# A change to a kernel

A Trainium2 kernel in Tile. Each change is traced through the code before it is run; then its result is given, and at the end why.

## The inputs

From the reference program:

~~~python
D_MODEL = 1024
BATCH = 1
SEQ = 512
DEPTH = 2
DEC_BATCH = 1
DEC_SEQ = 32
PAST_LEN = 512
CHUNK = 64
N_META = 16
D_MIX = D_MODEL
HD_ATT = 64
D_ATT = D_MIX // 2
H_ATT = D_ATT // HD_ATT
IDX_HEADS = 8
IDX_DIM = 64
TOPK_MAX = 256
HD_ML = 128
D_ML = D_MIX - D_ATT
H_ML = D_ML // HD_ML
CONV_W = 4
ROPE_THETA = 10000.0
Q_BLOCK = 16
EPS = 1e-6
SPLITS = (D_ATT, D_ATT, D_ATT, D_ATT, IDX_HEADS * IDX_DIM, IDX_DIM, IDX_HEADS,
          D_ML, D_ML, D_ML, D_ML, H_ML, H_ML)
D_IN = sum(SPLITS)
kernel_name = "hybrid_dsa_mlstm_stream_step"
_drawn_inputs = setup_inputs
def setup_inputs(seed: int = 0) -> dict:
    key = jax.random.key(seed)
    ks = jax.random.split(key, 24)
    nrm = jax.random.normal
    f32 = jnp.float32
    return {
        "x_prompt": nrm(ks[0], (BATCH, SEQ, D_MODEL), f32),
        "x_sample": nrm(ks[1], (DEC_BATCH, DEC_SEQ, D_MODEL), f32),
        "cache_k": nrm(ks[2], (DEPTH, DEC_BATCH, PAST_LEN, H_ATT, HD_ATT), f32),
        "cache_v": nrm(ks[3], (DEPTH, DEC_BATCH, PAST_LEN, H_ATT, HD_ATT), f32),
        "cache_kidx": nrm(ks[4], (DEPTH, DEC_BATCH, PAST_LEN, IDX_DIM), f32),
        "state_C": 0.5 * nrm(ks[5], (DEPTH, DEC_BATCH, H_ML, HD_ML, HD_ML), f32),
        "state_n": 0.5 * nrm(ks[6], (DEPTH, DEC_BATCH, H_ML, HD_ML), f32),
        "state_m": nrm(ks[7], (DEPTH, DEC_BATCH, H_ML), f32),
        "state_conv": nrm(ks[8], (DEPTH, DEC_BATCH, CONV_W - 1, D_ML), f32),
        "meta": nrm(ks[9], (N_META, D_MODEL), f32),
        "norm_g": 1.0 + 0.02 * nrm(ks[10], (DEPTH, D_MODEL), f32),
        "w_in": nrm(ks[11], (DEPTH, D_MODEL, D_IN), f32) * D_MODEL ** -0.5,
        "q_norm_g": 1.0 + 0.02 * nrm(ks[12], (DEPTH, HD_ATT), f32),
        "k_norm_g": 1.0 + 0.02 * nrm(ks[13], (DEPTH, HD_ATT), f32),
        "conv_w": nrm(ks[14], (DEPTH, CONV_W, D_ML), f32) * CONV_W ** -0.5,
        "conv_b": 0.02 * nrm(ks[15], (DEPTH, D_ML), f32),
        "wq_m": nrm(ks[16], (DEPTH, H_ML, HD_ML, HD_ML), f32) * HD_ML ** -0.5,
        "wk_m": nrm(ks[17], (DEPTH, H_ML, HD_ML, HD_ML), f32) * HD_ML ** -0.5,
        "b_igate": 0.1 * nrm(ks[18], (DEPTH, H_ML), f32),
        "b_fgate": jnp.linspace(3.0, 6.0, H_ML, dtype=f32)[None, :] + 0.1 * nrm(ks[19], (DEPTH, H_ML), f32),
        "head_norm_g": 1.0 + 0.02 * nrm(ks[20], (DEPTH, D_ML), f32),
        "skip": 1.0 + 0.02 * nrm(ks[21], (DEPTH, D_ML), f32),
        "w_out": nrm(ks[22], (DEPTH, D_MIX, D_MODEL), f32) * D_MIX ** -0.5,
    }
def setup_inputs(seed=0):
    import zlib
    import numpy as np
    out = dict(_drawn_inputs(seed))
    spreads = {}
    factors = {'state_n': 3.348, 'q_norm_g': 8.0, 'k_norm_g': 2.743, 'head_norm_g': 8.0, 'skip': 6.807}
    for name, (base, spread) in spreads.items():
        noise = np.random.default_rng([zlib.crc32(name.encode()), seed]).standard_normal(out[name].shape)
        drawn = base * np.exp(spread * noise) if base else spread * noise
        out[name] = jnp.asarray(drawn.astype(out[name].dtype))
    for name, factor in factors.items():
        out[name] = (out[name] * factor).astype(out[name].dtype)
    return out
~~~

## The kernel

This version passes the check below. Parts that the changes do not touch are left out, as marked.

~~~python
from contextlib import ExitStack
import numpy as np
import concourse.bacc as _bacc
import concourse.bass as bass
import concourse.tile as tile
from concourse import mybir
F32 = mybir.dt.float32
F32R = mybir.dt.float32r
BF = mybir.dt.bfloat16
I32 = mybir.dt.int32
AF = mybir.ActivationFunctionType
OP = mybir.AluOpType
P = 128
DEPTH = 2
DM = 1024
KT = DM // P
NTOK = 560
NS, NMETA, SEQ, PAST = 32, 16, 512, 512
EPS = 1e-6
NEG = -3.0e38
MASKED = -1.0e30
ROWS = [P, P, P, P, NS + NMETA]
COL = [48, 176, 304, 432, 0]
ORDER = [4, 0, 1, 2, 3]
HALVES = [(0, 304, [4, 0, 1]), (304, 560, [2, 3])]
SEGS = [(0, 32), (32, 48), (48, 176), (176, 304), (304, 432), (432, 560)]
NKEYS = [144, 272, 400, 528, 560]
XKEYS = [208, 336, 464, 560]
XROWS = [P, P, P, 96]
IDX_SCALE = 64 ** -0.5 * 8 ** -0.5
def _pieces():
    r = lambda a, b: np.arange(a, b)
    ps = [("KI", np.concatenate([r(2560, 2624), np.tile(r(4684, 4688), 8), r(4680, 4684), r(2624, 2632)]))]
    f = lambda n, o: [(f"{n}{i}", r(o + P * i, o + P * i + P)) for i in range(4)]
    qi, u, q, k, om, z, g = f("I", 2048), f("U", 2632), f("Q", 0), f("K", 512), f("O", 3656), f("Z", 4168), f("G", 1536)
    t = lambda n, o: [(f"{n}0", r(o, o + 256)), (f"{n}1", r(o + 256, o + 512))]
    ps += qi + u + t("M", 3144) + [k[0], q[0], k[1], q[1]] + t("V", 1024)
    return ps + om + [k[2], q[2]] + z + [k[3], q[3]] + g
PIECES = _pieces()
WIDTH = {n: len(c) for n, c in PIECES}
WIDTH.update({f"Y{i}": P for i in range(8)})
WORDER = [n for n, _ in PIECES] + [f"Y{i}" for i in range(8)]
WOFF = {}
_o = 0
for _n in WORDER:
    WOFF[_n] = _o
    _o += KT * WIDTH[_n]
WTOT = _o
def body(ctx, tc, nc, d):
    bufs = dict(wraw=3, whi=5, wlo=5, tok=10, at=10, m2=11, fr=3, fx=2, lg=4, gt=3, pt=3, cnp=2, sm=8, smn=6,
                smk=8, sta=6, pmx=2, pmt=2, m8=2)
    pool = ctx.enter_context(tc.tile_pool(name="sb", bufs=1))
    pp = ctx.enter_context(tc.tile_pool(name="ps", bufs=1, space=bass.MemoryType.PSUM))
    dr = ctx.enter_context(tc.tile_pool(name="dr", bufs=1, space=bass.MemoryType.DRAM))
    pbufs = dict(pj=2, sc=2, tp=2, pv=2)
    cnt = {}
    def T(tag, shape, dt=F32, name=None):
        cnt[tag] = cnt.get(tag, 0) + 1
        return pool.tile(shape, dt, tag=tag, bufs=bufs.get(tag, 1), name=name or f"{tag}_{cnt[tag]}")
    def PS(tag, shape=(P, 512)):
        cnt[tag] = cnt.get(tag, 0) + 1
        return pp.tile(list(shape), F32, tag=tag, bufs=pbufs[tag], name=f"{tag}_{cnt[tag]}")
    class prio:
        counters = {}
        def __init__(self, base):
            self.base = base
        def __enter__(self):
            self.saved = tc.cur_priority
            tc.cur_priority = prio.counters.get(self.base, self.base)
        def __exit__(self, *a):
            prio.counters[self.base] = tc.cur_priority
            tc.cur_priority = self.saved
            return False
    act, dve, gps, pe = nc.scalar, nc.vector, nc.gpsimd, nc.tensor
    def acopy(out, in_, scale=1.0):
        return act.activation(out, in_, AF.Copy, scale=scale)
    def dma(out, in_):
        return nc.sync.dma_start(out, in_)
    def dap(t, off, ap):
        return bass.AP(tensor=t.tensor, offset=t.offset + off, ap=ap)
    def V4(t, n=P):
        return t[:, :4 * n].rearrange("p (h e) -> p h e", h=4)
    Hh = T("Hh", [P, KT, NTOK], F32R)
    Hl = T("Hl", [P, KT, NTOK], F32R)
    wtiles = {}
    def load_piece(l, name):
        w = WIDTH[name]
        kk = 512 // w
        his, los = [], []
        with prio(l * 1000000 + 1000):
            for q in range(KT // kk):
                cut = lambda t: t[:, :kk * w].rearrange("p (k e) -> p k e", k=kk)
                raw, hi, lo = cut(T("wraw", [P, 512])), cut(T("whi", [P, 512], F32R)), cut(T("wlo", [P, 512], F32R))
                dma(raw, dap(d["w"], l * P * WTOT + WOFF[name] + q * kk * w, [[WTOT, P], [w, kk], [1, w]]))
                acopy(hi, raw)
                eng = gps if (name[0] in "OZGY" and q % 2) else dve
                eng.tensor_tensor(lo, raw, hi.bitcast(F32), op=OP.subtract)
                his.append(hi)
                los.append(lo)
        wtiles[l, name] = his, los, kk
    def mm_tok(l, name, j):
        his, los, kk = wtiles[l, name]
        R, c0 = ROWS[j], COL[j]
        ps = PS("pj")
        for k in range(KT):
            wh, wl = his[k // kk][:, k % kk], los[k // kk][:, k % kk]
            pe.matmul(ps[:R, :256], Hh[:, k, c0:c0 + R], wh, start=(k == 0), stop=False)
            pe.matmul(ps[:R, :256], Hh[:, k, c0:c0 + R], wl, start=False, stop=False)
            pe.matmul(ps[:R, :256], Hl[:, k, c0:c0 + R], wh, start=False, stop=(k == KT - 1))
        return ps
    def mm_feat(l, name, half, order=range(KT)):
        his, los, kk = wtiles[l, name]
        c0, c1, _ = HALVES[half]
        ps = PS("pj")
        o = ps[:WIDTH[name], :c1 - c0]
        for i, k in enumerate(order):
            wh, wl = his[k // kk][:, k % kk], los[k // kk][:, k % kk]
            pe.matmul(o, wh, Hh[:, k, c0:c1], start=(i == 0), stop=False)
            pe.matmul(o, wl, Hh[:, k, c0:c1], start=False, stop=False)
            pe.matmul(o, wh, Hl[:, k, c0:c1], start=False, stop=(i == KT - 1))
        return ps[:, :c1 - c0]
    def dup_split(src, hi, lo):
        for s in range(2):
            own, oth = slice(64 * s, 64 * s + 64), slice(64 - 64 * s, 128 - 64 * s)
            acopy(hi[s][own], src[own])
            acopy(hi[s][oth], src[own])
            dve.tensor_tensor(lo[s][own], src[own], hi[s][own].bitcast(F32), op=OP.subtract)
            dve.tensor_tensor(lo[s][oth], src[own], hi[s][own].bitcast(F32), op=OP.subtract)
    def stack_split(src, dst):
        for s in range(2):
            own, oth = slice(64 * s, 64 * s + 64), slice(64 - 64 * s, 128 - 64 * s)
            acopy(dst[s][own], src[own])
            dve.tensor_tensor(dst[s][oth], src[own], dst[s][own].bitcast(F32), op=OP.subtract)
    def rsqrt(v, n, tag, eng):
        R = v.shape[0]
        y, t = T(tag, [P, 40])[:R, :n], T(tag, [P, 40])[:R, :n]
        dve.tensor_scalar(y.bitcast(I32), v.bitcast(I32), -0.5, float(0x5F3759DF), op0=OP.mult, op1=OP.add)
        if eng is gps:
            gps.tensor_scalar(v, v, -0.5, None, op0=OP.mult)
            for _ in range(3):
                gps.tensor_tensor(t, y, y, op=OP.mult)
                gps.tensor_tensor(t, t, v, op=OP.mult)
                gps.tensor_scalar(t, t, 1.5, None, op0=OP.add)
                gps.tensor_tensor(y, t, y, op=OP.mult)
        else:
            for _ in range(3):
                dve.scalar_tensor_tensor(t, y, -0.5, v, op0=OP.mult, op1=OP.mult)
                dve.tensor_tensor(t, t, y, op=OP.mult)
                dve.scalar_tensor_tensor(y, t, 1.5, y, op0=OP.add, op1=OP.mult)
        return y
    def rope(v, n, e1, e2):
        rot = T("fx", [P, NTOK])[:32 * n]
        for b in range(n):
            o = b ^ 1
            dma(rot[32 * b:32 * b + 32], v[32 * o:32 * o + 32])
        e2.tensor_tensor(rot, rot, sinT[:32 * n], op=OP.mult)
        e1.tensor_tensor(v, v, cosT[:32 * n], op=OP.mult)
        e2.tensor_tensor(v, v, rot, op=OP.add)
    scratch = dr.tile([DEPTH, 2, 4, NTOK], F32, name="scratch")
    xscr = dr.tile([KT, P, NTOK], F32, name="xscr")
    hmscr = dr.tile([DEPTH, 4, P, NTOK], F32, name="hmscr")
    c2scr = dr.tile([DEPTH, 4, P, NTOK], F32, name="c2scr")
    def norm(l, xs, g):
        for c0, c1, js in HALVES:
            n = c1 - c0
            accs = [T("fx", [P, NTOK]) for _ in range(2)]
            for k in range(KT):
                a, e = accs[k % 2], (dve, gps)[k % 2]
                if k < 2:
                    act.activation(a[:, :n], xs[k][:, c0:c1], AF.Square)
                else:
                    sq = T("lg", [P, NTOK])
                    act.activation(sq[:, :n], xs[k][:, c0:c1], AF.Square)
                    e.tensor_tensor(a[:, :n], a[:, :n], sq[:, :n], op=OP.add)
            dve.tensor_tensor(accs[0][:, :n], accs[0][:, :n], accs[1][:, :n], op=OP.add)
            ps = PS("tp")
            for i, j in enumerate(js):
                o = COL[j] - c0
                pe.matmul(ps[:, i:i + 1], accs[0][:, o:o + P], ones, start=True, stop=True)
            v = T("smn", [P, 40])[:, :len(js)]
            dve.tensor_scalar(v, ps[:, :len(js)], 1.0 / DM, EPS, op0=OP.mult, op1=OP.add)
            rs = rsqrt(v, len(js), "smn", dve)
            psb = PS("tp")
            for i, j in enumerate(js):
                R, o = ROWS[j], COL[j] - c0
                pe.matmul(psb[:, o:o + R], rs[:R, i:i + 1].to_broadcast([R, P]), ident[:R, :R], start=True, stop=True)
            for k in range(KT):
                hf = T("lg", [P, NTOK])[:, :n]
                dve.scalar_tensor_tensor(hf, xs[k][:, c0:c1], g[:, k:k + 1], psb[:, :n], op0=OP.mult, op1=OP.mult)
                acopy(Hh[:, k, c0:c1], hf)
                (gps if k % 3 == 1 else dve).tensor_tensor(Hl[:, k, c0:c1], hf, Hh[:, k, c0:c1].bitcast(F32),
                                                           op=OP.subtract)
    def layer(l, x_in):
        B = l * 1000000
        sml = T("sml", [P, 30])
        dma(sml, d["small"][l])
        wqm, wkm = V4(T("pt", [P, 512])), V4(T("pt", [P, 512]))
        dma(wqm, d["wqm"][l])
        dma(wkm, d["wkm"][l])
        gbias = T("gbias", [4, 2])
        dma(gbias, d["gbias"][l])
        cns = T("cns", [P, 4, 129])
        dma(cns, d["cn_in"][l])
        smi = T("smi", [4, 1])
        dma(smi, d["m_in"][l])
        for n in ("KI", "I0", "I1", "I2", "I3")[l == 0:]:
            load_piece(l, n)
        ig, lf = T("m2", [P, NTOK])[0:4], T("m2", [P, NTOK])[0:4]
        wsb = T("lg", [P, NTOK])
        kraw = T("fr", [P, NTOK])[0:64]
        qraw = {}
        with prio(B + 200000):
            for p, half in ((0, 0), (0, 1), (1, 0), (1, 1), (2, 0), (2, 1), (3, 0), (3, 1)):
                c0, c1, _ = HALVES[half]
                cs = slice(c0, c1)
                if p == 0:
                    ps = mm_feat(l, "KI", half)
                    with prio(B + 100000):
                        acopy(kraw[:, cs], ps[0:64])
                        dve.tensor_scalar(lf[:, cs], ps[64:68], gbias[:, 1:2], None, op0=OP.add)
                        dve.tensor_scalar(ig[:, cs], ps[96:100], gbias[:, 0:1], None, op0=OP.add)
                        dve.tensor_copy(wsb[96:108, cs], ps[96:108])
                if half == 0:
                    qraw[p] = T("tok", [P, NTOK])
                ps = mm_feat(l, f"I{p}", half)
                with prio(B + 100000):
                    acopy(qraw[p][:, cs], ps)
        kip = T("kip", [P, 592], F32R)
        kis = T("at", [P, NTOK], F32R)
        with prio(B + 220000):
            gps.memset(kip[:, NTOK:592].bitcast(F32), 0.0)
            cki = T("lg", [P, NTOK])[0:64, 0:512]
            dma(cki, d["ckiT"][l])
            rope(kraw, 2, gps, dve)
            dma(d["kidx_out"][l], kraw)
            for dst, src in ((kip[:, 0:NTOK], kraw), (kis[:, 16:528], cki)):
                acopy(dst[0:64], src)
                dve.tensor_tensor(dst[64:128], src, dst[0:64].bitcast(F32), op=OP.subtract)
            gps.tensor_copy(kis[:, 0:16], kip[:, 32:48])
            gps.tensor_copy(kis[:, 528:560], kip[:, 0:32])
# ... lines 241 to 258 left out
        for p in range(4):
# ... lines 260 to 268 left out
            with prio(B + 240000):
                for x in (3, 0, 1, 2):
                    S = XKEYS[x]
# ... lines 272 to 303 left out
        with prio(B + 500000):
# ... lines 305 to 309 left out
            for x in (3, 0, 1, 2):
                R, S = XROWS[x], XKEYS[x]
# ... lines 312 to 336 left out
        with prio(B + 320000):
# ... lines 338 to 365 left out
            for js in ((4,), (0, 1, 2, 3)):
# ... lines 367 to 370 left out
                dve.tensor_copy(ta[:R, js[0]:js[0] + n], ps[:R, 0:n, 0:4])
                act.activation(te[:R, js[0]:js[0] + n],
                               ps[:R, 0:n, 32:96].rearrange("p a (b c) -> p a b c", c=32)[:, :, :, 0:4], AF.Exp)
        c2 = T("ca", [P, 4, NTOK])
        for m in range(4):
            load_piece(l, f"U{m}")
        with prio(B + 300000):
            for m in range(4):
                u = T("gt", [P, 566])
                dma(u[:, 0:3], d["conv_in"][l, :, m, :])
                gps.memset(u[:, 35:38], 0.0)
                ps = mm_feat(l, f"U{m}", 0)
                with prio(B + 100000):
                    acopy(u[:, 3:35], ps[:, 0:32])
                    acopy(u[:, 38:310], ps[:, 32:304])
                ps = mm_feat(l, f"U{m}", 1)
                with prio(B + 100000):
                    acopy(u[:, 310:566], ps)
                dma(d["sample_conv"][l, :, m, :], u[:, 32:35])
                dma(d["prompt_conv"][l, :, m, :], u[:, 563:566])
                y = T("gt", [P, 566])
                dve.tensor_scalar(y[:, :563], u[:, 0:563], sml[:, 4 * m:4 * m + 1], sml[:, 16 + m:17 + m],
                                  op0=OP.mult, op1=OP.add)
                for i in range(1, 4):
                    dve.scalar_tensor_tensor(y[:, :563], u[:, i:i + 563], sml[:, 4 * m + i:4 * m + i + 1], y[:, :563],
                                             op0=OP.mult, op1=OP.add)
                act.activation(u[:, 0:563], y[:, :563], AF.Tanh, scale=0.5)
                dve.scalar_tensor_tensor(c2[:, m, 0:32], u[:, 0:32], 1.0, y[:, 0:32], op0=OP.add, op1=OP.mult)
                dve.scalar_tensor_tensor(c2[:, m, 32:560], u[:, 35:563], 1.0, y[:, 35:563], op0=OP.add, op1=OP.mult)
                dma(c2scr[l, m], c2[:, m, :])
        load_piece(l, "M0")
        load_piece(l, "M1")
        v1 = {}
        with prio(B + 340000):
            for c in range(2):
                for j in ORDER:
                    R = ROWS[j]
                    if c == 0:
                        v1[j] = T("tok", [P, NTOK])[:, :516].rearrange("p (h e) -> p h e", e=129)
                        gps.memset(v1[j][:, :, 128:129], 1.0)
                    ps = mm_tok(l, f"M{c}", j)
                    with prio(B + 100000):
                        acopy(v1[j][:R, 2 * c:2 * c + 2, 0:128], ps[:R, :256].rearrange("p (h e) -> p h e", e=128))
        def ml_front(j):
            R, c0 = ROWS[j], COL[j]
            cs = slice(c0, c0 + R)
            bb, ei = (V4(T("m2", [P, NTOK]), R) for _ in range(2))
            dma(bb, dap(scratch, (l * 2) * 4 * NTOK + c0, [[0, P], [NTOK, 4], [1, R]]))
            dma(ei, dap(scratch, (l * 2 + 1) * 4 * NTOK + c0, [[0, P], [NTOK, 4], [1, R]]))
            mask = (causal4 if j == 4 else causal)[:R, None, :].to_broadcast([R, 4, R])
            gps.tensor_tensor(bb[:R], bb[:R], mask, op=OP.add)
            for h in range(4):
                act.activation(bb[:R, h], bb[:R, h], AF.Exp, bias=ta[:R, j, h:h + 1])
            proj = []
            for wt, scl in ((wqm, 0.5 * 128 ** -0.5), (wkm, 0.5)):
                ps = V4(PS("tp"))
                for h in range(4):
                    pe.matmul(ps[:, h, :R], wt[:, h, :], c2[:, h, cs], start=True, stop=True)
                o = V4(T("m2", [P, NTOK]))
                acopy(o[:, :, :R], ps[:, :, :R], scl)
                proj.append(o)
            qm, km = proj
            ps = V4(PS("tp"))
            for h in range(4):
                pe.transpose(ps[:R, h, :], km[:, h, :R], ident)
            kw = V4(T("m2", [P, NTOK]))
            dve.tensor_tensor(kw[:R], ps[:R], te[:R, j, 0, :, None].to_broadcast([R, 4, P]), op=OP.mult)
            psS = V4(PS("sc"))
            for h in range(4):
                pe.matmul(psS[:R, h, :R], km[:, h, :R], qm[:, h, :R], start=True, stop=True)
            dve.tensor_tensor(bb[:R], psS[:R, :, :R], bb[:R], op=OP.mult)
            gps.tensor_tensor(qm[:, :, :R], qm[:, :, :R], ei, op=OP.mult)
            return ei, qm, kw, bb
        def ml_mid(j, cn, ei, qm, kw, pm):
            R = ROWS[j]
# ... lines 446 to 502 left out
        def qk(n, p):
            load_piece(l, f"{n}{p}")
            g0 = 28 if n == "Q" else 29
            raw = T("fr", [P, NTOK])
            sq = T("sq", [P, NTOK])
            with prio(B + 400000 + 10000 * p):
                for half, (c0, c1, _) in enumerate(HALVES):
                    ps = mm_feat(l, f"{n}{p}", half)
                    with prio(B + 100000):
                        act.activation(raw[:, c0:c1], ps, AF.Copy, scale=sml[:, g0:g0 + 1])
                        act.activation(sq[:, c0:c1], ps, AF.Square)
                rope(raw, 4, gps, gps)
                ps = PS("tp")
                for j in range(5):
                    pe.matmul(ps[:, 2 * j:2 * j + 2], sq[:, COL[j]:COL[j] + P], blk, start=True, stop=True)
                ss = T("smk", [P, 40])[:, :10]
                dve.tensor_scalar(ss, ps[:, :10], 1.0 / 64, EPS, op0=OP.mult, op1=OP.add)
                rs = rsqrt(ss, 10, "smk", gps)
                if n == "Q":
                    gps.tensor_scalar(ssq[:, p].rearrange("p a b -> p (a b)"), rs, 0.125, None, op0=OP.mult)
                    rqh[p], rql[p] = ([T("at", [P, NTOK], F32R) for _ in range(2)] for _ in range(2))
                    dup_split(raw, rqh[p], rql[p])
                    return
                for c0, c1, js in HALVES:
                    psb = PS("tp")
                    for j in js:
                        R, o = ROWS[j], COL[j] - c0
                        for s in range(2):
                            pe.matmul(psb[64 * s:64 * s + 64, o:o + R],
                                      rs[:R, 2 * j + s:2 * j + s + 1].to_broadcast([R, 64]), ident[:R, :R],
                                      start=True, stop=True)
                    dve.tensor_tensor(raw[:, c0:c1], raw[:, c0:c1], psb[:, :c1 - c0], op=OP.mult)
                dma(d["k_out"][l, p], raw)
# ... lines 536 to 558 left out
        with prio(B + 360000):
            ml_back(ORDER[-1], nums[ORDER[-1]])
        vt = {}
        attn = T("ca", [P, 4, NTOK])
        def proj_v(c):
            load_piece(l, f"V{c}")
            with prio(B + 420000 + 1000 * c):
                for j in ORDER:
                    R = ROWS[j]
                    if c == 0:
                        vt[j] = T("tok", [P, NTOK])[:, :512]
                    ps = mm_tok(l, f"V{c}", j)
                    with prio(B + 100000):
                        acopy(vt[j][:R, 256 * c:256 * c + 256], ps[:R, :256])
                if c == 1:
                    acopy(vt[4][64:80], vt[4][32:48])
                    for j in ORDER:
                        dma(d["v_out"][l, COL[j]:COL[j] + ROWS[j]], vt[j][:ROWS[j]])
        def attend(p):
            pc = slice(p * P, (p + 1) * P)
            cv = T("cv", [P, 4, P])
            with prio(B + 550000):
                dma(cv, d["cv"][l].rearrange("(b p) e -> p b e", p=P)[:, :, pc])
                for j in ORDER:
                    R, S, c0 = ROWS[j], NKEYS[j], COL[j]
                    segs = [(0, S)] if S <= 512 else [(0, S // 2), (S // 2, S)]
                    lgs = [T("lg", [P, NTOK]) for _ in range(2)]
                    sts = [T("sta", [P, 8]) for _ in range(2)]
                    for i, (a, b) in enumerate(segs):
                        n = max(b - a, 256)
                        for s in range(2):
                            ps = PS("sc")
                            key = ks[p][s][:, a:a + n] if j == 4 else kk[p][s][:, 32 + a:32 + a + n]
                            pe.matmul(ps[:R, :n], rqh[p][s][:, c0:c0 + R], key, start=True, stop=False)
                            pe.matmul(ps[:R, :n], rql[p][s][:, c0:c0 + R], key, start=False, stop=True)
# ... lines 594 to 629 left out
                    else:
# ... lines 631 to 650 left out
                        for s in range(2):
                            hs = slice(64 * (2 * p + s), 64 * (2 * p + s) + 64)
                            m0 = 32 + 32 * s
                            pe.matmul(o[s], vt[4][m0:m0 + 16, hs], pmt[m0:m0 + 16, :], start=False, stop=True)
                    acopy(attn[:, p, c0:c0 + R], pv[:, 0:R])
        hmx = []
        def gate_o():
            for m in range(4):
                load_piece(l, f"O{m}")
            with prio(B + 600000):
                for m in range(4):
                    t = T("gt", [P, 566])
                    for half, (c0, c1, _) in enumerate(HALVES):
                        ps = mm_feat(l, f"O{m}", half)
                        with prio(B + 100000):
                            act.activation(t[:, c0:c1], ps, AF.Tanh, scale=0.5)
                    c2r = T("gt", [P, 566])[:, :NTOK]
                    dma(c2r, c2scr[l, m])
                    t = t[:, :NTOK]
                    hm = T("m2", [P, NTOK])
                    dma(hm, hmscr[l, m])
                    hmx.append(hm)
                    dve.scalar_tensor_tensor(t, t, 1.0, hm, op0=OP.add, op1=OP.mult)
                    dve.scalar_tensor_tensor(hm, c2r, sml[:, 24 + m:25 + m], t, op0=OP.mult, op1=OP.add)
        def gate_z(n, scl):
            for m in range(4):
                load_piece(l, f"{n}{m}")
            with prio(B + 640000):
                for m in range(4):
                    t = T("gt", [P, 566])
                    for half, (c0, c1, _) in enumerate(HALVES):
                        ps = mm_feat(l, f"{n}{m}", half)
                        with prio(B + 100000):
                            act.activation(t[:, c0:c1], ps, AF.Tanh, scale=0.5)
                            dve.scalar_tensor_tensor(t[:, c0:c1], t[:, c0:c1], 1.0, ps, op0=OP.add, op1=OP.mult)
                    v = hmx[m] if n == "Z" else attn[:, m]
                    dve.scalar_tensor_tensor(v, v, scl, t[:, :NTOK], op0=OP.mult, op1=OP.mult)
        proj_v(0)
        proj_v(1)
        gate_o()
# ... lines 691 to 700 left out
        with prio(B + 650000):
            for m in (4, 5, 6, 7, 0, 1, 2, 3):
                v = attn[:, m] if m < 4 else hmx[m - 4]
                acopy(Hh[:, m], v)
                dve.tensor_tensor(Hl[:, m], v, Hh[:, m].bitcast(F32), op=OP.subtract)
        for i in range(8):
            load_piece(l, f"Y{i}")
        ys = []
        xr = []
        with prio(B + 700000):
            for m in range(8):
                ys.append(T("m2", [P, NTOK]))
            def out(m, half):
                if half == 0:
                    xr.append(T("fr", [P, NTOK]))
                    dma(xr[m], x_in[m])
                c0, c1, _ = HALVES[half]
                ps = mm_feat(l, f"Y{m}", half, (4, 5, 6, 7, 0, 1, 2, 3))
                with prio(B + 100000):
                    dve.tensor_tensor(ys[m][:, c0:c1], ps, xr[m][:, c0:c1], op=OP.add)
                dst = d["y_out"] if l == DEPTH - 1 else xscr
                dma(dst[m, :, c0:c1], ys[m][:, c0:c1])
            for m in range(6):
                out(m, 0)
                out(m, 1)
            out(6, 0)
            out(7, 0)
            out(6, 1)
            out(7, 1)
        return ys
    ident = T("ident", [P, P])
    ones = T("ones", [P, 1])
    blk, blk4 = T("blk", [P, 2]), T("blk4", [P, 32])
    gvec = T("gvec", [P, DEPTH, KT])
    xs = [T("m2", [P, NTOK]) for _ in range(KT)]
    with prio(0):
        for i, (c0, c1, _) in enumerate(HALVES):
            for k in range(KT):
                dma(xs[k][:, c0:c1], d["x"][k, :, c0:c1])
            if i == 0:
                dma(ident, d["ident"])
                dma(gvec, d["gvec"])
                dma(blk, d["blk"])
                dma(blk4, d["blk4"])
                load_piece(0, WORDER[0])
        gps.memset(ones, 1.0)
    with prio(50000):
        norm(0, xs, gvec[:, 0])
    cosT, sinT = T("cosT", [P, NTOK]), T("sinT", [P, NTOK])
    dma(cosT, d["rcos"])
    dma(sinT, d["rsin"])
    causal = T("causal", [P, P])
    dma(causal, d["causal"])
    causal4 = T("causal4", [48, 48])
    dma(causal4, d["causal4"])
    ys = layer(0, d["x"])
    with prio(1000000 + 50000):
        norm(1, ys, gvec[:, 1])
    layer(1, xscr)
def _tables():
    half = 32
    freqs = (np.float32(10000.0) ** (-np.arange(half, dtype=np.float32) / np.float32(half))).astype(np.float32)
    pos = np.concatenate([NMETA + PAST + np.arange(NS), np.arange(NMETA), NMETA + np.arange(SEQ)]).astype(np.float32)
    ang = (freqs[:, None] * pos[None, :]).astype(np.float32)
    c, s = np.cos(ang), np.sin(ang)
    rcos = np.concatenate([c] * 4, 0).astype(np.float32)
    rsin = np.concatenate([-s, s, -s, s], 0).astype(np.float32)
    i = np.arange(P)
    causal = np.where(i[:, None] <= i[None, :], 0.0, MASKED).astype(np.float32)
    blk = ((i[:, None] // 64) == np.arange(2)[None, :]).astype(np.float32)
    blk4 = ((i[:, None] % 32) == np.arange(32)[None, :]).astype(np.float32)
    i = np.arange(48)
    same = (i[:, None] < 32) == (i[None, :] < 32)
    causal4 = np.where(same & (i[:, None] <= i[None, :]), 0.0, MASKED).astype(np.float32)
    return dict(ident=np.eye(P, dtype=np.float32), causal=causal, causal4=causal4, rcos=rcos, rsin=rsin, blk=blk,
                blk4=blk4)
def _layout(i):
# ... lines 778 to 784 left out
    pair = lambda a: np.tile(a, (1, 2))[:, :, None]
# ... lines 786 to 793 left out
        cv=f["cache_v"][:, 0].reshape(DEPTH, PAST, 512),
# ... lines 795 to 798 left out
        gvec=col(f["norm_g"]).transpose(1, 0, 2),
        small=small,
        wqm=f["wq_m"].transpose(0, 2, 1, 3), wkm=f["wk_m"].transpose(0, 2, 1, 3),
        gbias=np.stack([f["b_igate"], f["b_fgate"]], 2),
# ... lines 803 to 805 left out
OUTS = dict(y_out=(KT, P, NTOK), k_out=(DEPTH, 4, P, NTOK), v_out=(DEPTH, NTOK, 512), kidx_out=(DEPTH, 64, NTOK),
# ... lines 807 to 809 left out
    def state(n):
        cn = o[n + "_cn"]
        return (cn[:, :, :, :P].transpose(0, 2, 1, 3)[:, None], cn[:, :, :, P].transpose(0, 2, 1)[:, None],
                o[n + "_m"].reshape(DEPTH, 1, 4), o[n + "_conv"].transpose(0, 3, 2, 1).reshape(DEPTH, 1, 3, 512))
# ... lines 814 to 816 left out
    def kv(s):
        t = k[:, s].shape[1]
        return k[:, s].reshape(DEPTH, 1, t, 8, 64), v[:, s].reshape(DEPTH, 1, t, 8, 64), ki[:, s].reshape(DEPTH, 1, t, 64)
    r = (y[NS + NMETA:][None], y[:NS][None], *kv(slice(NS, NTOK)), *state("prompt"), *kv(slice(0, NS)), *state("sample"))
    return tuple(np.ascontiguousarray(a) for a in r)
def kernel(**inputs):
    arrays = _layout(inputs)
    nc = _bacc.Bacc("TRN2", target_bir_lowering=False, num_devices=1)
    d = {n: nc.dram_tensor(n, a.shape, mybir.dt.from_np(a.dtype), kind="ExternalInput").ap() for n, a in arrays.items()}
    for n, s in OUTS.items():
        d[n] = nc.dram_tensor(n, s, F32, kind="ExternalOutput").ap()
# ... lines 828 to 835 left out
~~~

## The check

Each version is built for the chip and then run in the instruction-level simulator with its race detector on. The run must end, and the outputs must be finite and agree with the reference within bounds. A version can fail by a data race, a semaphore race, a deadlock, NaN or inf, wrong values, a read of memory that it has not written, or a refusal by the build. The simulator fills memory that was never written with NaN and refuses most reads of bytes that still belong to an earlier tile. Tile gives a tile its slot at its first write; tiles of one tag take their slots in the order in which the code first writes them, while other ready work may be reordered; a deadlock over slots is found when the kernel is built.

## Change 1, to the kernel above

~~~diff
--- before.py
+++ after.py
@@ -34,7 +34,7 @@
     f = lambda n, o: [(f"{n}{i}", r(o + P * i, o + P * i + P)) for i in range(4)]
     qi, u, q, k, om, z, g = f("I", 2048), f("U", 2632), f("Q", 0), f("K", 512), f("O", 3656), f("Z", 4168), f("G", 1536)
     t = lambda n, o: [(f"{n}0", r(o, o + 256)), (f"{n}1", r(o + 256, o + 512))]
-    ps += qi + u + t("M", 3144) + [k[0], q[0], k[1], q[1]] + t("V", 1024)
+    ps = qi[:2] + ps + qi[2:] + u + t("M", 3144) + [k[0], q[0], k[1], q[1]] + t("V", 1024)
     return ps + om + [k[2], q[2]] + z + [k[3], q[3]] + g
 PIECES = _pieces()
 WIDTH = {n: len(c) for n, c in PIECES}
@@ -47,7 +47,7 @@
     _o += KT * WIDTH[_n]
 WTOT = _o
 def body(ctx, tc, nc, d):
-    bufs = dict(wraw=3, whi=5, wlo=5, tok=10, at=10, m2=11, fr=3, fx=2, lg=4, gt=3, pt=3, cnp=2, sm=8, smn=6,
+    bufs = dict(wraw=3, whi=5, wlo=5, tok=10, at=10, h=16, m2=11, fr=3, fx=2, lg=4, gt=3, pt=3, cnp=2, sm=8, smn=6,
                 smk=8, sta=6, pmx=2, pmt=2, m8=2)
     pool = ctx.enter_context(tc.tile_pool(name="sb", bufs=1))
     pp = ctx.enter_context(tc.tile_pool(name="ps", bufs=1, space=bass.MemoryType.PSUM))
@@ -55,6 +55,7 @@
     pbufs = dict(pj=2, sc=2, tp=2, pv=2)
     cnt = {}
     def T(tag, shape, dt=F32, name=None):
+        tag = swap.get(tag, tag)
         cnt[tag] = cnt.get(tag, 0) + 1
         return pool.tile(shape, dt, tag=tag, bufs=bufs.get(tag, 1), name=name or f"{tag}_{cnt[tag]}")
     def PS(tag, shape=(P, 512)):
@@ -80,9 +81,9 @@
         return bass.AP(tensor=t.tensor, offset=t.offset + off, ap=ap)
     def V4(t, n=P):
         return t[:, :4 * n].rearrange("p (h e) -> p h e", h=4)
-    Hh = T("Hh", [P, KT, NTOK], F32R)
-    Hl = T("Hl", [P, KT, NTOK], F32R)
     wtiles = {}
+    H = {}
+    swap = {}
     def load_piece(l, name):
         w = WIDTH[name]
         kk = 512 // w
@@ -104,9 +105,10 @@
         ps = PS("pj")
         for k in range(KT):
             wh, wl = his[k // kk][:, k % kk], los[k // kk][:, k % kk]
-            pe.matmul(ps[:R, :256], Hh[:, k, c0:c0 + R], wh, start=(k == 0), stop=False)
-            pe.matmul(ps[:R, :256], Hh[:, k, c0:c0 + R], wl, start=False, stop=False)
-            pe.matmul(ps[:R, :256], Hl[:, k, c0:c0 + R], wh, start=False, stop=(k == KT - 1))
+            hh, hl = (t[:, c0:c0 + R] for t in H[k])
+            pe.matmul(ps[:R, :256], hh, wh, start=(k == 0), stop=False)
+            pe.matmul(ps[:R, :256], hh, wl, start=False, stop=False)
+            pe.matmul(ps[:R, :256], hl, wh, start=False, stop=(k == KT - 1))
         return ps
     def mm_feat(l, name, half, order=range(KT)):
         his, los, kk = wtiles[l, name]
@@ -115,9 +117,10 @@
         o = ps[:WIDTH[name], :c1 - c0]
         for i, k in enumerate(order):
             wh, wl = his[k // kk][:, k % kk], los[k // kk][:, k % kk]
-            pe.matmul(o, wh, Hh[:, k, c0:c1], start=(i == 0), stop=False)
-            pe.matmul(o, wl, Hh[:, k, c0:c1], start=False, stop=False)
-            pe.matmul(o, wh, Hl[:, k, c0:c1], start=False, stop=(i == KT - 1))
+            hh, hl = (t[:, c0:c1] for t in H[k])
+            pe.matmul(o, wh, hh, start=(i == 0), stop=False)
+            pe.matmul(o, wl, hh, start=False, stop=False)
+            pe.matmul(o, wh, hl, start=False, stop=(i == KT - 1))
         return ps[:, :c1 - c0]
     def dup_split(src, hi, lo):
         for s in range(2):
@@ -160,37 +163,34 @@
     xscr = dr.tile([KT, P, NTOK], F32, name="xscr")
     hmscr = dr.tile([DEPTH, 4, P, NTOK], F32, name="hmscr")
     c2scr = dr.tile([DEPTH, 4, P, NTOK], F32, name="c2scr")
-    def norm(l, xs, g):
+    def take(l, k, x, c0, c1, sums):
+        g = gvec[:, l, k:k + 1]
+        hh, hl = H[l, k]
+        n = c1 - c0
+        if k == 0:
+            act.activation(sums[:, c0:c1], x, AF.Square)
+        else:
+            sq = T("lg", [P, NTOK])[:, :n]
+            act.activation(sq, x, AF.Square)
+            gps.tensor_tensor(sums[:, c0:c1], sums[:, c0:c1], sq, op=OP.add)
+        acopy(hh[:, c0:c1], x, g)
+        dve.scalar_tensor_tensor(hl[:, c0:c1], x, g, hh[:, c0:c1].bitcast(F32), op0=OP.mult, op1=OP.subtract)
+    def norm(sums):
+        ps = PS("tp")
+        for j in range(5):
+            pe.matmul(ps[:, j:j + 1], sums[:, COL[j]:COL[j] + P], ones, start=True, stop=True)
+        v = T("smn", [P, 40])[:, :5]
+        dve.tensor_scalar(v, ps[:, :5], 1.0 / DM, EPS, op0=OP.mult, op1=OP.add)
+        rc = rsqrt(v, 5, "smn", dve)
+        rrow = T("rrow", [P, NTOK])
         for c0, c1, js in HALVES:
-            n = c1 - c0
-            accs = [T("fx", [P, NTOK]) for _ in range(2)]
-            for k in range(KT):
-                a, e = accs[k % 2], (dve, gps)[k % 2]
-                if k < 2:
-                    act.activation(a[:, :n], xs[k][:, c0:c1], AF.Square)
-                else:
-                    sq = T("lg", [P, NTOK])
-                    act.activation(sq[:, :n], xs[k][:, c0:c1], AF.Square)
-                    e.tensor_tensor(a[:, :n], a[:, :n], sq[:, :n], op=OP.add)
-            dve.tensor_tensor(accs[0][:, :n], accs[0][:, :n], accs[1][:, :n], op=OP.add)
             ps = PS("tp")
-            for i, j in enumerate(js):
-                o = COL[j] - c0
-                pe.matmul(ps[:, i:i + 1], accs[0][:, o:o + P], ones, start=True, stop=True)
-            v = T("smn", [P, 40])[:, :len(js)]
-            dve.tensor_scalar(v, ps[:, :len(js)], 1.0 / DM, EPS, op0=OP.mult, op1=OP.add)
-            rs = rsqrt(v, len(js), "smn", dve)
-            psb = PS("tp")
-            for i, j in enumerate(js):
+            for j in js:
                 R, o = ROWS[j], COL[j] - c0
-                pe.matmul(psb[:, o:o + R], rs[:R, i:i + 1].to_broadcast([R, P]), ident[:R, :R], start=True, stop=True)
-            for k in range(KT):
-                hf = T("lg", [P, NTOK])[:, :n]
-                dve.scalar_tensor_tensor(hf, xs[k][:, c0:c1], g[:, k:k + 1], psb[:, :n], op0=OP.mult, op1=OP.mult)
-                acopy(Hh[:, k, c0:c1], hf)
-                (gps if k % 3 == 1 else dve).tensor_tensor(Hl[:, k, c0:c1], hf, Hh[:, k, c0:c1].bitcast(F32),
-                                                           op=OP.subtract)
-    def layer(l, x_in):
+                pe.matmul(ps[:, o:o + R], rc[:R, j:j + 1].to_broadcast([R, P]), ident[:R, :R], start=True, stop=True)
+            acopy(rrow[:, c0:c1], ps[:, :c1 - c0])
+        return rc, rrow
+    def layer(l, x_in, sums):
         B = l * 1000000
         sml = T("sml", [P, 30])
         dma(sml, d["small"][l])
@@ -199,32 +199,41 @@
         dma(wkm, d["wkm"][l])
         gbias = T("gbias", [4, 2])
         dma(gbias, d["gbias"][l])
-        cns = T("cns", [P, 4, 129])
+        cns = T("cc", [P, 516]).rearrange("p (h e) -> p h e", e=129)
         dma(cns, d["cn_in"][l])
         smi = T("smi", [4, 1])
         dma(smi, d["m_in"][l])
-        for n in ("KI", "I0", "I1", "I2", "I3")[l == 0:]:
+        for n in ("I0", "I1", "KI", "I2", "I3")[l == 0:]:
             load_piece(l, n)
         ig, lf = T("m2", [P, NTOK])[0:4], T("m2", [P, NTOK])[0:4]
         wsb = T("lg", [P, NTOK])
         kraw = T("fr", [P, NTOK])[0:64]
         qraw = {}
-        with prio(B + 200000):
-            for p, half in ((0, 0), (0, 1), (1, 0), (1, 1), (2, 0), (2, 1), (3, 0), (3, 1)):
-                c0, c1, _ = HALVES[half]
-                cs = slice(c0, c1)
-                if p == 0:
-                    ps = mm_feat(l, "KI", half)
-                    with prio(B + 100000):
-                        acopy(kraw[:, cs], ps[0:64])
-                        dve.tensor_scalar(lf[:, cs], ps[64:68], gbias[:, 1:2], None, op0=OP.add)
-                        dve.tensor_scalar(ig[:, cs], ps[96:100], gbias[:, 0:1], None, op0=OP.add)
-                        dve.tensor_copy(wsb[96:108, cs], ps[96:108])
-                if half == 0:
-                    qraw[p] = T("tok", [P, NTOK])
+        def proj_i(p):
+            qraw[p] = T("tok", [P, NTOK])
+            for half, (c0, c1, _) in enumerate(HALVES):
                 ps = mm_feat(l, f"I{p}", half)
                 with prio(B + 100000):
-                    acopy(qraw[p][:, cs], ps)
+                    acopy(qraw[p][:, c0:c1], ps)
+        with prio(B + 200000):
+            proj_i(0)
+            proj_i(1)
+        with prio(B + 50000):
+            rc, rrow = norm(sums)
+        with prio(B + 200000):
+            for half, (c0, c1, _) in enumerate(HALVES):
+                cs = slice(c0, c1)
+                ps = mm_feat(l, "KI", half)
+                with prio(B + 100000):
+                    dve.tensor_tensor(kraw[:, cs], ps[0:64], rrow[0:64, cs], op=OP.mult)
+                    dve.tensor_tensor(lf[:, cs], ps[64:68], rrow[64:68, cs], op=OP.mult)
+                    dve.tensor_tensor(ig[:, cs], ps[96:100], rrow[96:100, cs], op=OP.mult)
+                    dve.tensor_tensor(wsb[96:108, cs], ps[96:108], rrow[96:108, cs], op=OP.mult)
+            gps.tensor_scalar(lf, lf, gbias[:, 1:2], None, op0=OP.add)
+            gps.tensor_scalar(ig, ig, gbias[:, 0:1], None, op0=OP.add)
+            gps.tensor_tensor(wsb[96:108], wsb[96:108], rrow[96:108], op=OP.mult)
+            proj_i(2)
+            proj_i(3)
         kip = T("kip", [P, 592], F32R)
         kis = T("at", [P, NTOK], F32R)
         with prio(B + 220000):
@@ -381,11 +390,11 @@
                 gps.memset(u[:, 35:38], 0.0)
                 ps = mm_feat(l, f"U{m}", 0)
                 with prio(B + 100000):
-                    acopy(u[:, 3:35], ps[:, 0:32])
-                    acopy(u[:, 38:310], ps[:, 32:304])
+                    dve.tensor_tensor(u[:, 3:35], ps[:, 0:32], rrow[:, 0:32], op=OP.mult)
+                    dve.tensor_tensor(u[:, 38:310], ps[:, 32:304], rrow[:, 32:304], op=OP.mult)
                 ps = mm_feat(l, f"U{m}", 1)
                 with prio(B + 100000):
-                    acopy(u[:, 310:566], ps)
+                    dve.tensor_tensor(u[:, 310:566], ps, rrow[:, 304:560], op=OP.mult)
                 dma(d["sample_conv"][l, :, m, :], u[:, 32:35])
                 dma(d["prompt_conv"][l, :, m, :], u[:, 563:566])
                 y = T("gt", [P, 566])
@@ -410,7 +419,8 @@
                         gps.memset(v1[j][:, :, 128:129], 1.0)
                     ps = mm_tok(l, f"M{c}", j)
                     with prio(B + 100000):
-                        acopy(v1[j][:R, 2 * c:2 * c + 2, 0:128], ps[:R, :256].rearrange("p (h e) -> p h e", e=128))
+                        acopy(v1[j][:R, 2 * c:2 * c + 2, 0:128], ps[:R, :256].rearrange("p (h e) -> p h e", e=128),
+                              rc[:R, j:j + 1])
         def ml_front(j):
             R, c0 = ROWS[j], COL[j]
             cs = slice(c0, c0 + R)
@@ -516,8 +526,13 @@
                 for j in range(5):
                     pe.matmul(ps[:, 2 * j:2 * j + 2], sq[:, COL[j]:COL[j] + P], blk, start=True, stop=True)
                 ss = T("smk", [P, 40])[:, :10]
-                dve.tensor_scalar(ss, ps[:, :10], 1.0 / 64, EPS, op0=OP.mult, op1=OP.add)
+                r10 = rc[:, :, None].to_broadcast([P, 5, 2])
+                js = lambda t: t.rearrange("p (j s) -> p j s", s=2)
+                dve.scalar_tensor_tensor(js(ss), js(ps[:, :10]), 1.0 / 64, r10, op0=OP.mult, op1=OP.mult)
+                gps.tensor_tensor(js(ss), js(ss), r10, op=OP.mult)
+                gps.tensor_scalar(ss, ss, EPS, None, op0=OP.add)
                 rs = rsqrt(ss, 10, "smk", gps)
+                gps.tensor_tensor(js(rs), js(rs), r10, op=OP.mult)
                 if n == "Q":
                     gps.tensor_scalar(ssq[:, p].rearrange("p a b -> p (a b)"), rs, 0.125, None, op0=OP.mult)
                     rqh[p], rql[p] = ([T("at", [P, NTOK], F32R) for _ in range(2)] for _ in range(2))
@@ -569,14 +584,14 @@
                         vt[j] = T("tok", [P, NTOK])[:, :512]
                     ps = mm_tok(l, f"V{c}", j)
                     with prio(B + 100000):
-                        acopy(vt[j][:R, 256 * c:256 * c + 256], ps[:R, :256])
+                        acopy(vt[j][:R, 256 * c:256 * c + 256], ps[:R, :256], rc[:R, j:j + 1])
                 if c == 1:
                     acopy(vt[4][64:80], vt[4][32:48])
                     for j in ORDER:
                         dma(d["v_out"][l, COL[j]:COL[j] + ROWS[j]], vt[j][:ROWS[j]])
         def attend(p):
             pc = slice(p * P, (p + 1) * P)
-            cv = T("cv", [P, 4, P])
+            cv = V4(T("cc", [P, 516]))
             with prio(B + 550000):
                 dma(cv, d["cv"][l].rearrange("(b p) e -> p b e", p=P)[:, :, pc])
                 for j in ORDER:
@@ -663,7 +678,8 @@
                     for half, (c0, c1, _) in enumerate(HALVES):
                         ps = mm_feat(l, f"O{m}", half)
                         with prio(B + 100000):
-                            act.activation(t[:, c0:c1], ps, AF.Tanh, scale=0.5)
+                            dve.tensor_tensor(t[:, c0:c1], ps, rrow[:, c0:c1], op=OP.mult)
+                            act.activation(t[:, c0:c1], t[:, c0:c1], AF.Tanh, scale=0.5)
                     c2r = T("gt", [P, 566])[:, :NTOK]
                     dma(c2r, c2scr[l, m])
                     t = t[:, :NTOK]
@@ -677,14 +693,15 @@
                 load_piece(l, f"{n}{m}")
             with prio(B + 640000):
                 for m in range(4):
-                    t = T("gt", [P, 566])
+                    t, z = T("gt", [P, 566])[:, :NTOK], T("gt", [P, 566])[:, :NTOK]
                     for half, (c0, c1, _) in enumerate(HALVES):
                         ps = mm_feat(l, f"{n}{m}", half)
                         with prio(B + 100000):
-                            act.activation(t[:, c0:c1], ps, AF.Tanh, scale=0.5)
-                            dve.scalar_tensor_tensor(t[:, c0:c1], t[:, c0:c1], 1.0, ps, op0=OP.add, op1=OP.mult)
+                            dve.tensor_tensor(z[:, c0:c1], ps, rrow[:, c0:c1], op=OP.mult)
+                            act.activation(t[:, c0:c1], z[:, c0:c1], AF.Tanh, scale=0.5)
+                    dve.scalar_tensor_tensor(t, t, 1.0, z, op0=OP.add, op1=OP.mult)
                     v = hmx[m] if n == "Z" else attn[:, m]
-                    dve.scalar_tensor_tensor(v, v, scl, t[:, :NTOK], op0=OP.mult, op1=OP.mult)
+                    dve.scalar_tensor_tensor(v, v, scl, t, op0=OP.mult, op1=OP.mult)
         proj_v(0)
         proj_v(1)
         gate_o()
@@ -701,33 +718,32 @@
         with prio(B + 650000):
             for m in (4, 5, 6, 7, 0, 1, 2, 3):
                 v = attn[:, m] if m < 4 else hmx[m - 4]
-                acopy(Hh[:, m], v)
-                dve.tensor_tensor(Hl[:, m], v, Hh[:, m].bitcast(F32), op=OP.subtract)
+                hh, hl = H[m]
+                acopy(hh, v)
+                dve.tensor_tensor(hl, v, hh.bitcast(F32), op=OP.subtract)
         for i in range(8):
             load_piece(l, f"Y{i}")
-        ys = []
-        xr = []
+        if l + 1 < DEPTH:
+            nsums = T("fx", [P, NTOK])
+            for k in range(KT):
+                H[l + 1, k] = T("at" if k < 5 else "tok", [P, NTOK], F32R), T("at" if k < 5 else "tok", [P, NTOK], F32R)
+        dst = d["y_out"] if l == DEPTH - 1 else xscr
         with prio(B + 700000):
             for m in range(8):
-                ys.append(T("m2", [P, NTOK]))
-            def out(m, half):
-                if half == 0:
-                    xr.append(T("fr", [P, NTOK]))
-                    dma(xr[m], x_in[m])
-                c0, c1, _ = HALVES[half]
-                ps = mm_feat(l, f"Y{m}", half, (4, 5, 6, 7, 0, 1, 2, 3))
-                with prio(B + 100000):
-                    dve.tensor_tensor(ys[m][:, c0:c1], ps, xr[m][:, c0:c1], op=OP.add)
-                dst = d["y_out"] if l == DEPTH - 1 else xscr
-                dma(dst[m, :, c0:c1], ys[m][:, c0:c1])
-            for m in range(6):
-                out(m, 0)
-                out(m, 1)
-            out(6, 0)
-            out(7, 0)
-            out(6, 1)
-            out(7, 1)
-        return ys
+                y, xr = T("m2", [P, NTOK]), T("fr", [P, NTOK])
+                dma(xr, x_in[m])
+                for half, (c0, c1, _) in enumerate(HALVES):
+                    ps = mm_feat(l, f"Y{m}", half, (4, 5, 6, 7, 0, 1, 2, 3))
+                    with prio(B + 100000):
+                        dve.tensor_tensor(y[:, c0:c1], ps, xr[:, c0:c1], op=OP.add)
+                    dma(dst[m, :, c0:c1], y[:, c0:c1])
+                    if l + 1 < DEPTH:
+                        take(l + 1, m, y[:, c0:c1], c0, c1, nsums)
+        if l + 1 < DEPTH:
+            for k in range(KT):
+                H[k] = H[l + 1, k]
+            swap.update(at="h")
+            return nsums
     ident = T("ident", [P, P])
     ones = T("ones", [P, 1])
     blk, blk4 = T("blk", [P, 2]), T("blk4", [P, 32])
@@ -744,8 +760,13 @@
                 dma(blk4, d["blk4"])
                 load_piece(0, WORDER[0])
         gps.memset(ones, 1.0)
+    sums = T("fx", [P, NTOK])
+    for k in range(KT):
+        H[k] = H[0, k] = T("h", [P, NTOK], F32R), T("h", [P, NTOK], F32R)
     with prio(50000):
-        norm(0, xs, gvec[:, 0])
+        for c0, c1, _ in HALVES:
+            for k in range(KT):
+                take(0, k, xs[k][:, c0:c1], c0, c1, sums)
     cosT, sinT = T("cosT", [P, NTOK]), T("sinT", [P, NTOK])
     dma(cosT, d["rcos"])
     dma(sinT, d["rsin"])
@@ -753,10 +774,8 @@
     dma(causal, d["causal"])
     causal4 = T("causal4", [48, 48])
     dma(causal4, d["causal4"])
-    ys = layer(0, d["x"])
-    with prio(1000000 + 50000):
-        norm(1, ys, gvec[:, 1])
-    layer(1, xscr)
+    sums = layer(0, d["x"], sums)
+    layer(1, xscr, sums)
 def _tables():
     half = 32
     freqs = (np.float32(10000.0) ** (-np.arange(half, dtype=np.float32) / np.float32(half))).astype(np.float32)
~~~

### Trace

1. Hunks in order:
- `_pieces`: `I0`, `I1` move ahead of `KI`, so `WOFF` and `WORDER[0]` change.
- `bufs`: `h=16` added; `tok=10`, `at=10` unchanged.
- `T`: the tag goes through `swap`.
- `Hh`, `Hl` removed; dictionaries `H` and `swap` added.
- `mm_tok`, `mm_feat`: operands come from `H[k]`.
- `take` and the new `norm`: tags `lg`, `smn`, `rrow`, PSUM `tp`.
- `layer` head: `cns` on tag `cc`; `KI` handled after `I0`, `I1`; scaling by `rrow`.
- `U`, `M`, `V`, `O`, `Z`, `G` evacuations scaled by `rrow` or `rc`.
- `qk`: factor `r10`.
- `attend`: `cv` on tag `cc`.
- Layer tail: `H[l + 1, k]` on `at` for k < 5, else `tok`; `nsums` on `fx`; `swap.update(at="h")`.
- Set-up: sixteen `h` tiles, `take` for layer 0, `sums` passed to `layer`.

2. Weight order. The early `load_piece(0, WORDER[0])` now loads `I0`, and `("I0", "I1", "KI", "I2", "I3")[l == 0:]` skips `I0` in layer 0 only. Consumption is `proj_i(0)`, `proj_i(1)`, `KI`, `proj_i(2)`, `proj_i(3)`, the same order, so the 5-slot `whi` and `wlo` rings see matching sequences. How `_layout` packs the weights is left out.

3. Names in the matmuls. Set-up assigns `H[k] = H[0, k] = T("h"), T("h")`, and `take(0, k, ...)` writes both halves of both tiles before the projections read them. For layer 1, `take(l + 1, m, ...)` writes `H[1, m]`, and `H[k] = H[l + 1, k]` is set only after all layer 0 code has been traced. The `Y` matmuls of layer 0 therefore still use the layer 0 tiles. That closes the naming question.

4. Arithmetic of the deferred norm. `hh + hl` equals g·x, and r is applied after projection. For the indexer, `wsb` is multiplied by `rrow` on evacuation and again by `gps.tensor_tensor(wsb[96:108], wsb[96:108], rrow[96:108], ...)`, once for itself and once for the unscaled `qraw`. For Q and K, `ss` becomes ps·r/64·r + EPS, and `rs` is then multiplied by r, which equals r·rsqrt(mean·r² + EPS). `rc[:, :, None]` has five columns and the column order 2j+s matches `"p (j s)"`. The values agree with the old form.

5. Operands. GpSimd touches only `lf`, `ig`, `wsb`, `rrow`, `ss`, `rs`, `rc` and `sums`, all in SBUF; the Trainium skill's PSUM page forbids GpSimd any PSUM operand, and none appears. Each new VectorE evacuation has one PSUM input and one SBUF input, starting at matching partitions (0, 64 or 96). `acopy(hh, x, g)` takes a `[P,1]` scale, which ScalarE allows. `rc` is a `smn` tile held through a layer; three `smn` tiles per layer against six slots leaves room. `sums[:, COL[j]:COL[j] + P]` for j = 4 is 0:128, so `rc` is written on all partitions.

6. Does sharing `cc` block? `cns` is first written at the layer head and used by the recurrence, which ends before `attend` in code; the four `cv` tiles then follow, and layer 1's `cns` follows them. The recurrence reads no `cv`. Lines inside `ml_mid` are left out; nothing printed makes a layer's `cns` wait for that layer's `cv` tiles.

7. `fx` has two slots. `sums` dies after `norm`'s five matmuls; `rope` in the same layer uses the other slot or waits for that release. `nsums` is first written at the tail of layer 0, after every rope there. No standing holder remains.

8. `at` in layer 0's tail: ten tiles for k = 0..4, first written in `take` once `y` is being formed, when attention of layer 0 is finished and its `at` tiles can be released. In layer 1, `at` requests map to `h`, with sixteen slots, freed when layer 0's last `Y` matmul has read `H[0, k]`. That closes too.

9. `tok` is the other donor. k = 5, 6, 7 take two tiles each: 6 of 10 slots, from the end of layer 0. When do they free? In layer 1 they are read by every `mm_feat` and `mm_tok`, rewritten by `acopy(hh, v)`, and read last by the `Y` projections. So `tok` has 10 − 6 = 4 slots through layer 1. `swap.update(at="h")` redirects `at` only, so `qraw`, `v1` and `vt` still ask for `tok`.

10. `qraw`, layer 1: four tiles, four slots. This fits exactly.

11. `v1`, layer 1: five tiles, in the order j = 4, 0, 1, 2, 3. The fifth, `v1[3]`, waits in `gps.memset(v1[j][:, :, 128:129], 1.0)`. Can another `v1` free first? `M0`, j = 3 holds one of two `pj` banks, and `M1` for j = 4, 0, 1, 2 can pass through the other, since those tiles already have slots. The recurrence for block 4 can then consume `v1[4]`, using `tp`, `sc` and whatever the left-out lines use. A release is therefore possible, if ready work is reordered; this place is not a certain cycle.

12. `vt`, layer 1: `proj_v(0)` first-writes `vt[4]`, `vt[0]`, `vt[1]`, `vt[2]`, which fill the four slots once `v1` is gone. `acopy(vt[3][:R, 0:256], ...)` needs an eleventh `tok` slot: 6 + 4 are held. Which could free?
- `vt[4]` is read by `pe.matmul(o[s], vt[4][m0:m0 + 16, hs], ...)` in `attend(p)` for every p, including p = 2 and 3.
- `vt[0]` to `vt[2]` hold values of earlier keys that later query blocks need for each head pair; those matmuls are in left-out lines of `attend`.
- The `H[1, 5..7]` tiles free only after `Y`.

13. Could `attend(3)` run without `vt[3]`? The `V0` j = 3 result keeps one `pj` bank until its copy runs. `V1` for j = 4, 0, 1, 2 drains through the other bank; `V1` j = 3 then occupies it, because its copy also targets `vt[3]`. Both `pj` banks are now held. `WORDER` places `O`, `K2`, `Q2`, `Z`, `K3`, `Q3`, `G` and `Y` after `V1`, and each takes a `pj` tile later in that tag's order. So neither `attend(2)`, `attend(3)` nor `Y` gets its inputs, and neither `vt[4]` nor `H` can release.

14. The cycle: `vt[3]` waits for a `tok` slot; every slot's release waits for later projections or attention; those wait for `pj` banks, and query block 3 needs `vt[3]` itself. Layer 0 does not meet this, because its `H` lives in `h` and `tok` has all ten slots for five `vt` tiles.

15. Remaining places. `gt`: `gate_z` takes two of three per m, and each `t`, `z` pair is released after its product. `m2`: one `y` per m, released after its stores and `take`. SBUF: sixteen 2240-byte `h` tiles equal the removed `Hh` plus `Hl` (35840 bytes); `rrow` adds 2240 and `cc` saves 2048, a small growth.

16. Weighing: arithmetic, operands and names close. The tight `v1` step is only possible trouble, while the fifth `vt` tile in layer 1 has no slot on any schedule. The forecast is a slot deadlock over `tok`, found when the kernel is built.

Verdict before the run: it deadlocks (chance of passing: 4 in 100).

### Result

The version deadlocked.

~~~text
DeadlockException: Deadlock detected!
Tile cc_7_9625 (needed by I-9626, InstDMACopy from kernel.py::79) is waiting for a slot of tag 'cc' of pool 'sb' (bufs=1); all of that tag's slots are held by cc_6_6310.
Tile pmx_19_9794 (needed by I-9795, InstMemset from kernel.py::647) is waiting for a slot of tag 'pmx' of pool 'sb' (bufs=2); all of that tag's slots are held by pmx_17_9706, pmx_18_9748.
Tile tok_29_7834 (needed by I-7835, InstMemset from kernel.py::419) is waiting for a slot of tag 'tok' of pool 'sb' (bufs=10); all of that tag's slots are held by tok_15_5764, tok_16_5765, tok_17_5766, tok_18_5767, tok_19_5768, tok_20_5769, tok_25_7722, tok_26_7750, tok_27_7778, tok_28_7806.
Tile pv_89_8214 (needed by I-8215, InstMatmult from kernel.py::472) is waiting for a slot of tag 'pv' of pool 'ps' (bufs=2); all of that tag's slots are held by pv_87_8202, pv_88_8208.
Tile pj_123_8044 (needed by I-8045, InstMatmult from kernel.py::121) is waiting for a slot of tag 'pj' of pool 'ps' (bufs=2); all of that tag's slots are held by pj_117_7836, pj_122_7966.
Tile whi_122_8459 (needed by I-8462, InstActivation from kernel.py::77) is waiting for a slot of tag 'whi' of pool 'sb' (bufs=5); all of that tag's slots are held by whi_117_8031, whi_118_8037, whi_119_8235, whi_120_8241, whi_121_8453.
Tile wraw_125_9014 (needed by I-9017, InstDMACopy from kernel.py::79) is waiting for a slot of tag 'wraw' of pool 'sb' (bufs=3); all of that tag's slots are held by wraw_122_8458, wraw_123_8688, wraw_124_8694.
If the tiles on a line above must be live at the same time, raise bufs= for their tag or give some of them another tag.
  line 847, in kernel: with tile.TileContext(nc, schedule_with_timeline_sim=True) as tc:
~~~

## Trying a fix

Step 9 found the shortage, and step 11 named the place. `tok_29_7834` is `v1[3]`, waiting in the memset at line 419; `tok_15` to `tok_20` are the six `H[1, 5..7]` tiles, and `tok_25` to `tok_28` the four earlier `v1`. Layer 1 needs a fifth working slot.

~~~diff
--- before.py
+++ after.py
@@ -743,5 +743,5 @@
             for k in range(KT):
                 H[k] = H[l + 1, k]
-            swap.update(at="h")
+            swap.update(at="h", tok="h")
             return nsums
     ident = T("ident", [P, P])
~~~

Layer 1 draws `qraw`, `v1` and `vt` from the sixteen `h` slots, free after layer 0's `Y`. At most five are live in code order, likely beside at most ten former `at` tiles: 15 of 16. The pool grows by nothing. The shared tag adds ordering between the two families, and left-out lines could hide a larger `at` peak. Values and races after the build are untested, but a pass is more likely than not. Chance of passing: 77 in 100.

The patched version passed the check.

The run confirms that the build orders every instruction and that the outputs agree; it was not run on a chip. The patch cures the shortage: layer 1's `qraw`, `v1` and `vt` leave the tag that `H[1, 5..7]` holds. The change stays whole. The price is one first-write order for both families in `h`, and four idle `tok` slots. "15 of 16" rests on left-out lines; the pass does not prove that peak.

## Why change 1 failed

A tile waits at its first write while every slot of its tag is held, and the build stops when no holder can be released; the check states that rule, the message names the ten holders, and the code gives the count. Before the change `Hh` and `Hl` had tags of their own, so all ten `tok` slots were left to `qraw`, `v1` and `vt`, with at most five tiles needed together.

On a chip. The build stops while the instructions are being ordered, so no program exists and nothing reaches a chip.

The trace in hindsight. The mechanism was right, but the place was one stage late. Step 9 decided it: "10 − 6 = 4 slots". Step 11 picked out the fifth `v1` tile but is false in "this place is not a certain cycle", which leaned on left-out recurrence lines: the build stopped exactly there. It counted one `pj` bank held and let `M1` use the other, without its j = 3 result taking that one too; step 13 made that count for `V`. Step 16's "only possible trouble" for `v1` falls with it. Steps 12 to 14 describe a `vt` cycle that the build never reached; the patched version removes that shortage with the same line. The printed code does not show which reader kept `v1[4]`. Step 5's list of what GpSimd touches leaves out `sq` and `gbias`; both are in SBUF, so its conclusion stands.

To carry over. When long-lived tiles are moved onto a tag used by others, subtract them from its `bufs` and compare the rest with every later group live at once, following the first shortage through the PSUM banks that its undrained results hold.
